# Step order of the layer plan, input load split over two queues, and the final norm and output stage shared between ScalarE and VectorE

A Trainium2 kernel in raw Bass, reviewed for correctness before it was run.

## The reference

~~~python
import math
import jax, jax.numpy as jnp
from jax import lax
import numpy as np
D_MODEL = 1024
BATCH = 1
SEQ = 512
DEPTH = 2
N_MEM = 256
EPS = 1e-6
MLA_HEADS = 8
MLA_Q_RANK = 384
MLA_KV_RANK = 256
MLA_NOPE = 64
MLA_ROPE = 32
MLA_V = 64
ROPE_BASE = 10000.0
Q_BLOCK = 128
HG_HEADS = 4
HG_KEY = 128
HG_VAL = 128
HG_CHUNK = 64
HG_KW = HG_HEADS * HG_KEY
HG_VW = HG_HEADS * HG_VAL
GM_GROUPS = 4
GM_GROUP_CH = 128
GM_CHUNK = 128
GM_WIDTH = GM_GROUPS * GM_GROUP_CH
X_HEADS = 4
X_HEAD_DIM = D_MODEL // X_HEADS
D_FF = -(-8 * D_MODEL // (3 * 256)) * 256
IN_SIZES = (MLA_Q_RANK, MLA_KV_RANK, MLA_ROPE,
            HG_KW, HG_KW, HG_VW, HG_VW,
            2 * GM_WIDTH,
            3 * D_MODEL)
IN_WIDTH = sum(IN_SIZES)
kernel_name = "hybrid_mla_hgrn2_gmlp_block"
def rms_norm(x, g):
    xf = x.astype(jnp.float32)
    y = xf * lax.rsqrt(jnp.mean(xf * xf, axis=-1, keepdims=True) + EPS)
    return (y * g.astype(jnp.float32)).astype(x.dtype)
def layer_norm(x, g, b):
    xf = x.astype(jnp.float32)
    mu = jnp.mean(xf, axis=-1, keepdims=True)
    var = jnp.mean(jnp.square(xf - mu), axis=-1, keepdims=True)
    y = (xf - mu) * lax.rsqrt(var + EPS)
    return (y * g.astype(jnp.float32) + b.astype(jnp.float32)).astype(x.dtype)
def split_sizes(z, sizes):
    out, start = [], 0
    for s in sizes:
        out.append(z[..., start:start + s])
        start += s
    return out
def apply_rope(x, cos, sin):
    xf = x.astype(jnp.float32)
    x1, x2 = jnp.split(xf, 2, axis=-1)
    y = jnp.concatenate([x1 * cos - x2 * sin, x1 * sin + x2 * cos], axis=-1)
    return y.astype(x.dtype)
def mla(c_q, c_kv, k_r, q_norm, w_uq, kv_norm, w_ukv, cos, sin):
    B, S, _ = c_q.shape
    q = (rms_norm(c_q, q_norm) @ w_uq).reshape(B, S, MLA_HEADS, MLA_NOPE + MLA_ROPE)
    q_nope, q_rope = q[..., :MLA_NOPE], q[..., MLA_NOPE:]
    q_rope = apply_rope(q_rope, cos[:, :, None, :], sin[:, :, None, :])
    kv = (rms_norm(c_kv, kv_norm) @ w_ukv).reshape(B, S, MLA_HEADS, MLA_NOPE + MLA_V)
    k_nope, v = kv[..., :MLA_NOPE], kv[..., MLA_NOPE:]
    k_rope = apply_rope(k_r, cos, sin)
    q = jnp.concatenate([q_nope, q_rope], axis=-1)
    k = jnp.concatenate([k_nope, jnp.broadcast_to(k_rope[:, :, None, :], (B, S, MLA_HEADS, MLA_ROPE))], axis=-1)
    scale = (MLA_NOPE + MLA_ROPE) ** -0.5
    nb = S // Q_BLOCK
    q_blocks = q.reshape(B, nb, Q_BLOCK, MLA_HEADS, MLA_NOPE + MLA_ROPE).transpose(1, 0, 2, 3, 4)
    key_idx = jnp.arange(S)
    def block(args):
        qb, bi = args
        s = jnp.einsum('bqhd,bkhd->bhqk', qb, k).astype(jnp.float32) * scale
        q_idx = bi * Q_BLOCK + jnp.arange(Q_BLOCK)
        mask = key_idx[None, :] <= q_idx[:, None]
        s = jnp.where(mask[None, None], s, jnp.finfo(jnp.float32).min)
        p = jax.nn.softmax(s, axis=-1).astype(v.dtype)
        return jnp.einsum('bhqk,bkhd->bqhd', p, v)
    o = lax.map(block, (q_blocks, jnp.arange(nb)))
    return o.transpose(1, 0, 2, 3, 4).reshape(B, S, MLA_HEADS * MLA_V)
def hgrn2(q_in, f_in, i_in, g_in, lb, head_norm):
    B, S, _ = q_in.shape
    dt = q_in.dtype
    f32 = jnp.float32
    lb = lb.reshape(HG_HEADS, HG_KEY).astype(f32)
    fr = f_in.reshape(B, S, HG_HEADS, HG_KEY).astype(f32)
    log_f = jnp.logaddexp(jnp.log(lb), jnp.log1p(-lb) + jax.nn.log_sigmoid(fr))
    k = (1.0 - lb) * jax.nn.sigmoid(-fr)
    q = jax.nn.silu(q_in.astype(f32)).reshape(B, S, HG_HEADS, HG_KEY)
    v = i_in.astype(f32).reshape(B, S, HG_HEADS, HG_VAL)
    nc = S // HG_CHUNK
    def to_chunks(t, d):
        return t.reshape(B, nc, HG_CHUNK, HG_HEADS, d).transpose(1, 0, 3, 2, 4)
    causal = jnp.tril(jnp.ones((HG_CHUNK, HG_CHUNK), dtype=bool))
    def step(state, xs):
        qc, kc, vc, lfc = xs
        b = jnp.cumsum(lfc, axis=2)
        o_inter = jnp.einsum('bhck,bhkv->bhcv', qc * jnp.exp(b), state)
        diff = b[:, :, :, None, :] - b[:, :, None, :, :]
        decay = jnp.exp(jnp.where(causal[None, None, :, :, None], diff, -jnp.inf))
        attn = jnp.einsum('bhtk,bhtsk,bhsk->bhts', qc, decay, kc)
        o = o_inter + jnp.einsum('bhts,bhsv->bhtv', attn, vc)
        b_last = b[:, :, -1:, :]
        new_state = jnp.exp(b_last[:, :, 0, :])[..., None] * state + \
            jnp.einsum('bhsk,bhsv->bhkv', kc * jnp.exp(b_last - b), vc)
        return new_state, o
    state0 = jnp.zeros((B, HG_HEADS, HG_KEY, HG_VAL), f32)
    _, o = lax.scan(step, state0, (to_chunks(q, HG_KEY), to_chunks(k, HG_KEY),
                                   to_chunks(v, HG_VAL), to_chunks(log_f, HG_KEY)))
    o = o.transpose(1, 0, 3, 2, 4).reshape(B, S, HG_HEADS, HG_VAL)
    g = g_in.astype(f32).reshape(B, S, HG_HEADS, HG_VAL)
    o = rms_norm(o, head_norm) * jax.nn.silu(g)
    return o.reshape(B, S, HG_VW).astype(dt)
def gmlp(uv_in, ln_g, ln_b, w_s, b_s):
    B, S, _ = uv_in.shape
    u, v = jnp.split(jax.nn.gelu(uv_in, approximate=False), 2, axis=-1)
    v = layer_norm(v, ln_g, ln_b)
    nc = S // GM_CHUNK
    v = v.reshape(B, nc, GM_CHUNK, GM_GROUPS, GM_GROUP_CH)
    w = w_s * jnp.tril(jnp.ones((GM_CHUNK, GM_CHUNK), w_s.dtype))[None]
    mixed = jnp.einsum('gts,bnsgc->bntgc', w, v) + b_s.T[None, None, :, :, None]
    return u * mixed.reshape(B, S, GM_WIDTH)
def cross_attn(h, m, w_q, w_kv, w_o):
    B, S, _ = h.shape
    q = (h @ w_q).reshape(B, S, X_HEADS, X_HEAD_DIM)
    kv = (m @ w_kv).reshape(B, m.shape[1], 2, X_HEADS, X_HEAD_DIM)
    k, v = kv[:, :, 0], kv[:, :, 1]
    s = jnp.einsum('bqhd,bkhd->bhqk', q, k).astype(jnp.float32) * (X_HEAD_DIM ** -0.5)
    p = jax.nn.softmax(s, axis=-1).astype(v.dtype)
    o = jnp.einsum('bhqk,bkhd->bqhd', p, v).reshape(B, S, D_MODEL)
    return o @ w_o
def setup_inputs(seed: int = 0) -> dict:
    key = jax.random.key(seed)
    ks = iter(jax.random.split(key, 40))
    f32 = jnp.float32
    def w(shape, fan_in):
        return jax.random.normal(next(ks), shape, f32) * fan_in ** -0.5
    def gain(shape):
        return 1.0 + 0.05 * jax.random.normal(next(ks), shape, f32)
    L = DEPTH
    x = jax.random.normal(next(ks), (BATCH, SEQ, D_MODEL), f32)
    mem = jax.random.normal(next(ks), (BATCH, N_MEM, D_MODEL), f32)
    offset = jax.random.randint(next(ks), (BATCH, 1), 0, 1024, dtype=jnp.int32)
    positions = offset + jnp.arange(SEQ, dtype=jnp.int32)[None, :]
    return {
        "x": x, "mem": mem, "positions": positions,
        "mix_norm": gain((L, D_MODEL)),
        "w_in": w((L, D_MODEL, IN_WIDTH), D_MODEL),
        "mla_q_norm": gain((L, MLA_Q_RANK)),
        "mla_w_uq": w((L, MLA_Q_RANK, MLA_HEADS * (MLA_NOPE + MLA_ROPE)), MLA_Q_RANK),
        "mla_kv_norm": gain((L, MLA_KV_RANK)),
        "mla_w_ukv": w((L, MLA_KV_RANK, MLA_HEADS * (MLA_NOPE + MLA_V)), MLA_KV_RANK),
        "hg_lower_bounds": 0.5 * jax.random.normal(next(ks), (L, HG_KW), f32),
        "hg_head_norm": gain((L, HG_VAL)),
        "gm_ln_g": gain((L, GM_WIDTH)),
        "gm_ln_b": 0.02 * jax.random.normal(next(ks), (L, GM_WIDTH), f32),
        "gm_w_s": w((L, GM_GROUPS, GM_CHUNK, GM_CHUNK), GM_CHUNK),
        "gm_b_s": 1.0 + 0.02 * jax.random.normal(next(ks), (L, GM_GROUPS, GM_CHUNK), f32),
        "w_branch_a": w((L, MLA_HEADS * MLA_V, D_MODEL), MLA_HEADS * MLA_V),
        "w_branch_b": w((L, HG_VW, D_MODEL), HG_VW),
        "w_branch_c": w((L, GM_WIDTH, D_MODEL), GM_WIDTH),
        "w_mix_out": w((L, D_MODEL, D_MODEL), D_MODEL),
        "xa_norm": gain((L, D_MODEL)),
        "mem_norm": gain((L, D_MODEL)),
        "xa_w_q": w((L, D_MODEL, D_MODEL), D_MODEL),
        "xa_w_kv": w((L, D_MODEL, 2 * D_MODEL), D_MODEL),
        "xa_w_o": w((L, D_MODEL, D_MODEL), D_MODEL),
        "ffn_norm": gain((L, D_MODEL)),
        "ffn_w_in": w((L, D_MODEL, 2 * D_FF), D_MODEL),
        "ffn_w_out": w((L, D_FF, D_MODEL), D_FF),
        "final_norm": gain((D_MODEL,)),
    }
def reference(x, mem, positions, mix_norm, w_in, mla_q_norm, mla_w_uq, mla_kv_norm, mla_w_ukv,
              hg_lower_bounds, hg_head_norm, gm_ln_g, gm_ln_b, gm_w_s, gm_b_s,
              w_branch_a, w_branch_b, w_branch_c, w_mix_out,
              xa_norm, mem_norm, xa_w_q, xa_w_kv, xa_w_o,
              ffn_norm, ffn_w_in, ffn_w_out, final_norm):
    inv_freq = ROPE_BASE ** (-jnp.arange(0, MLA_ROPE, 2, dtype=jnp.float32) / MLA_ROPE)
    ang = positions.astype(jnp.float32)[..., None] * inv_freq
    cos, sin = jnp.cos(ang), jnp.sin(ang)
    gamma = jax.nn.softmax(hg_lower_bounds.astype(jnp.float32), axis=0)
    cums = jnp.cumsum(gamma, axis=0)
    lower_bounds = cums - cums[0:1]
    for l in range(DEPTH):
        h = rms_norm(x, mix_norm[l])
        z = h @ w_in[l]
        c_q, c_kv, k_r, hq, hf, hi, hg, guv, gates = split_sizes(z, IN_SIZES)
        y_a = mla(c_q, c_kv, k_r, mla_q_norm[l], mla_w_uq[l], mla_kv_norm[l], mla_w_ukv[l], cos, sin) @ w_branch_a[l]
        y_b = hgrn2(hq, hf, hi, hg, lower_bounds[l], hg_head_norm[l]) @ w_branch_b[l]
        y_c = gmlp(guv, gm_ln_g[l], gm_ln_b[l], gm_w_s[l], gm_b_s[l]) @ w_branch_c[l]
        g_a, g_b, g_c = jnp.split(jax.nn.sigmoid(gates), 3, axis=-1)
        x = x + (g_a * y_a + g_b * y_b + g_c * y_c) @ w_mix_out[l]
        h = rms_norm(x, xa_norm[l])
        m = rms_norm(mem, mem_norm[l])
        x = x + cross_attn(h, m, xa_w_q[l], xa_w_kv[l], xa_w_o[l])
        h = rms_norm(x, ffn_norm[l])
        gt, up = jnp.split(h @ ffn_w_in[l], 2, axis=-1)
        x = x + (jax.nn.silu(gt) * up) @ ffn_w_out[l]
    return rms_norm(x, final_norm)
_drawn_inputs = setup_inputs
def setup_inputs(seed=0):
    import zlib
    import numpy as np
    out = dict(_drawn_inputs(seed))
    spreads = {}
    factors = {'mla_q_norm': 8.0,
     'mla_kv_norm': 6.441,
     'hg_lower_bounds': 12.187,
     'gm_ln_g': 3.35,
     'gm_ln_b': 8.0,
     'gm_b_s': 6.175,
     'xa_norm': 8.0,
     'mem_norm': 5.479}
    for name, (base, spread) in spreads.items():
        noise = np.random.default_rng([zlib.crc32(name.encode()), seed]).standard_normal(out[name].shape)
        drawn = base * np.exp(spread * noise) if base else spread * noise
        out[name] = __import__('jax').numpy.asarray(drawn.astype(out[name].dtype))
    for name, factor in factors.items():
        out[name] = (out[name] * factor).astype(out[name].dtype)
    return out
~~~

## The kernel before

This version passed the check below.

Parts that the change does not touch are left out, as marked.

~~~python
from contextlib import ExitStack
import numpy as np
import concourse.bass as bass
from concourse import mybir
F32 = mybir.dt.float32
F32R = mybir.dt.float32r
BF16 = mybir.dt.bfloat16
I32 = mybir.dt.int32
ALU = mybir.AluOpType
ACT = mybir.ActivationFunctionType
AX = mybir.AxisListType
P = 128
DM, T, L, NM = 1024, 512, 2, 256
EPS = 1e-6
KT = DM // P
TT = T // P
QR, KVR, NOPE, ROPE, VD, HA = 384, 256, 64, 32, 64, 8
HG, CH = 4, 64
NCH = T // CH
XH, XD = 4, 256
FF = 2816
FT = FF // P
O_CQ, O_CKV = 0, QR
O_KR = O_CKV + KVR
O_HQ = O_KR + ROPE
O_HF, O_HI, O_HG = O_HQ + 512, O_HQ + 1024, O_HQ + 1536
O_GU = O_HQ + 2048
O_GV = O_GU + 512
O_GATE = O_GV + 512
NEG = -1e30
VECS = [("mix_norm", 8, L), ("final_norm", 8, 1), ("xa_norm", 8, L), ("mem_norm", 8, L), ("ffn_norm", 8, L), ("mla_q_norm", 3, L),
        ("mla_kv_norm", 2, L), ("hg_head_norm", 1, L), ("gm_ln_g", 4, L), ("gm_ln_b", 4, L),
        ("hg_lower_bounds", 4, L)]
VROW, VCUR, VN = {}, {}, {}
# ... lines 35 to 39 left out
VROWS, VCOLS = _r, _c
LEVELS = [32, 16, 8, 4, 2, 1]
NL = len(LEVELS)
CUM, SUF = NL, NL + 1
C_ID, C_TRI, C_IDB, C_NEGB, C_SEG = 0, P, 2 * P, 5 * P // 2, 3 * P
C_MASK = C_SEG + (NL + 2) * P
C_FREQ = C_MASK + (NL + 1) * P
CCOLS = C_FREQ + 2
TABLES = 5
# ... lines 49 to 60 left out
        up_s, up_t = (s // h) % 2 == 1, (t // h) % 2 == 1
        c[:, C_SEG + n * P:C_SEG + (n + 1) * P] = same & ((up_t & up_s & (s <= t)) | (~up_t & ~up_s & (s > t)))
        c[:, C_MASK + n * P:C_MASK + (n + 1) * P] = same & ~up_s & up_t
    same = s // CH == t // CH
    c[:, C_SEG + CUM * P:C_SEG + (CUM + 1) * P] = same & (s <= t)
    c[:, C_SEG + SUF * P:C_SEG + (SUF + 1) * P] = same & (s > t)
    c[:, C_MASK + NL * P:C_MASK + (NL + 1) * P] = np.eye(P)
    freq = (10000.0 ** (-np.arange(0, ROPE, 2) / ROPE)).astype(np.float32)
    c[NOPE:NOPE + half, C_FREQ] = freq
    c[NOPE + half:NOPE + ROPE, C_FREQ] = freq
    c[NOPE:NOPE + half, C_FREQ + 1] = -1.0
    c[NOPE + half:NOPE + ROPE, C_FREQ + 1] = 1.0
    return c
def plan():
    u = lambda name, j=0: ("u", name, j)
    p = [u("gv", 0), ("norm", "mix"), ("angle", 0), u("gv", 1), ("lb",), u("gv", 2), ("angle", 1), u("gv", 3), u("hf", 0), ("gm_mean",)]
    p += [("gm_ws",), u("gu", 0), ("f_1", 0), ("angle", 2), u("gu", 1), ("gm_var",), ("f_2", 0), u("gu", 2), ("angle", 3), u("gu", 3)]
    p += [("gm_vt",), ("f_3", 0), ("angle", 4), u("hi", 0), ("sin",), ("gm_mix",), u("hq", 0), u("hg", 0), ("hg_vt", 0)]
    for h in range(HG):
        n = h + 1
        more = n < HG
        nxt = [u("hq", n), u("hf", n), u("hi", n), u("hg", n)] if more else [u("cq", 0), u("cq", 1), u("cq", 2), u("gate_b", 0)]
        p += [("hg_lf", h), u("gate_c", 2 * h)]
        p += [("hg_exp", h, 0), nxt[0], u("y_c", 2 * h), ("hg_attn", h, 0), u("gate_c", 2 * h + 1), ("hg_state", h, 0)]
        p += ([("hg_norm", h - 1)] if h else []) + [("hg_exp", h, 1), nxt[1], ("hg_out", h, 0)] + ([("hg_ob", h - 1)] if h else [])
        p += [u("y_c", 2 * h + 1)] + ([("f_1", n)] if more else [])
        p += [("hg_attn", h, 1), nxt[2], ("hg_state", h, 1)] + ([("f_2", n)] if more else []) + [nxt[3], ("hg_out", h, 1)]
        p += [("f_3", n), ("hg_vt", n)] if more else []
    p += [("cq_split",), u("ckv", 0), ("hg_norm", HG - 1), ("norm_q",), u("ckv", 1), ("hg_ob", HG - 1), u("kr"), u("q", 0), ("norm_kv",)]
    p += [("kr_rot",), u("k", 0), ("q_rot", 0), u("v"), u("gate_b", 1)]
    for h in range(HA):
        p += [("mla_s", h), u("y_b", h)]
        if h + 1 < HA:
            p += [u("q", h + 1), ("mla_t", h), u("k", h + 1), ("q_rot", h + 1), ("mla_v", h)]
            p += [u("gate_b", h + 2) if h + 2 < HA else u("gate_a", 0)]
        else:
            p += [u("gate_a", 1), ("mla_t", h), ("mla_v", h)]
    for j in range(8):
        p += ([u("gate_a", j)] if j > 1 else []) + ([("mem_1",)] if j == 4 else [("mem",)] if j == 6 else []) + [u("y_a", j)]
    p += [u("xk", 0), u("xk", 1)] + [u("mix", j) for j in range(8)]
    p += [u("xk", 2), u("xk", 3), ("norm", "xa"), u("xq", 0), u("xq", 1), ("x_s", 0), u("xq", 2), u("xq", 3), ("x_t", 0), ("x_s", 1)]
    p += [u("xk", 4), u("xk", 5)] + [u("xv", j) for j in range(4)] + [("x_t", 1), ("x_v", 0), u("xq", 4), u("xq", 5), ("x_s", 2)]
    p += [u("xk", 6), u("xk", 7), ("x_v", 1), u("xq", 6), ("x_t", 2), u("xq", 7), ("x_s", 3)]
    p += [u("xv", j) for j in range(4, 8)] + [("x_t", 3), ("x_v", 2), ("x_v", 3)]
    p += [u("xo", j) for j in range(8)]
    for j in range(FT):
        p += [u("fg", j)] + ([("norm", "ffn")] if j == 0 else []) + [u("fu", j)]
    p += [u("fo", j) for j in range(24)]
    return p
PLAN = plan()
READERS_PLAN = list(PLAN)
for _s in (("norm", "mix"), ("norm", "ffn")):
    _i = READERS_PLAN.index(_s)
    READERS_PLAN[_i - 1:_i + 1] = [_s, READERS_PLAN[_i - 1]]
UNITS = [s[1:] for s in PLAN if s[0] == "u"]
UNIT_AT = {s: n for n, s in enumerate(UNITS)}
NU = len(UNITS)
FO_KT = [8, 8, 6]
GATES = [u for u in UNITS if u[0][:5] == "gate_"]
GATE_AT = {u: i for i, u in enumerate(GATES)}
Y_OF = [("y_" + u[0][-1], u[1]) for u in GATES]
NS, NR = 4, 3
LEFT_OUT = UNIT_AT[("k", 4)]
PLACE = [n + (n >= LEFT_OUT) for n in range(NU)]
# ... lines 125 to 130 left out
P_OFF = [0, 128, 384, 768]
PT_OFF = [0, 512, 896, 1152]
# ... lines 133 to 150 left out
def build(nc, a, out, known):
# ... lines 152 to 155 left out
    with ExitStack() as ctx:
        sems = {}
        def sem(name):
            if name not in sems:
                sems[name] = ctx.enter_context(nc.semaphore(name))
# ... lines 161 to 203 left out
        TILE = 2048
# ... lines 205 to 232 left out
        RA, RB, RC = B0 + 8, B0 + 16, B0 + 24
# ... lines 234 to 241 left out
        W = RC + 8
# ... lines 243 to 296 left out
        xv = at("xv", RB, [P, 2, DM])
        xq = at("xq", RA, [P, KT, T])
        xoH = at("xoH", W, [P, KT, T], F32R)
        xoL = at("xoL", RA, [P, KT, T], F32R)
        xp = at("xp", B0, [P, 2, 4, NM])
        xpt = at("xpt", B0 + 4, [P, 2, 2, T])
        fH = at("fH", B0, [P, FT, T], F32R)
        fL = at("fL", W, [P, FT, T], F32R)
        seg = at("seg", W + 19, [P, (NL + 2) * P])
        pos = at("pos", W + 22, [P, T], I32)
        ang = at("ang", W + 23, [P, T])
        red, kk = (at("red0", W + 9, [P, T]), at("red1", W + 10, [P, T])), at("turns", W + 21, [P, T])
        rows = at("rows", W, [P, P])
        lbw = at("lbw", W + 0.25, [P, 8, L * 4])
        xin = at("xin", RA, [P, TT, DM])
        gain = at("gain", W + 22, [P, DM])
        otok = at("otok", W, [P, TT, DM])
        PS = ctx.enter_context(nc.psum_tensor("PS", [P, 8, 512], F32))
        def bank(*step):
            return PS[:, bank_of.get(step, 0), :]
        def col(name, j=0):
            return cur[:, VCUR[name] + j:VCUR[name] + j + 1]
        block = ctx.enter_context(nc.Block())
        def source(l, name, j):
            def cols(w, lo, n, k0=0, kt=None):
                rows_ = w.shape[1] if kt is None else kt * P
                return w[bass.ds(l, 1), k0:k0 + rows_, lo:lo + n].rearrange("o (k p) n -> p (o k) n", p=P)
            win = a["w_in"]
            at_in = {"gv": O_GV, "gu": O_GU, "hq": O_HQ, "hf": O_HF, "hi": O_HI, "hg": O_HG, "cq": O_CQ, "ckv": O_CKV,
                     "gate_a": O_GATE, "gate_b": O_GATE + DM, "gate_c": O_GATE + 2 * DM}
            if name in at_in:
# ... lines 328 to 336 left out
            if name == "mix":
                return cols(a["w_mix_out"], j * P, P)
            if name == "xk":
                return cols(a["xa_w_kv"], j * P, P)
            if name == "xv":
                return cols(a["xa_w_kv"], DM + (j // 4) * 512, 512, (j % 4) * 2 * P, 2)
            if name == "xq":
                return cols(a["xa_w_q"], j * P, P)
            if name == "xo":
                return cols(a["xa_w_o"], j * P, P)
            if name == "fg":
                return cols(a["ffn_w_in"], j * P, P)
            if name == "fu":
                return cols(a["ffn_w_in"], FF + j * P, P)
            return cols(a["ffn_w_out"], (j // 3) * P, P, sum(FO_KT[:j % 3]) * P, FO_KT[j % 3])
        per_slot = [sum(1 for q in PLACE if q % NR == s) for s in range(NR)]
        @block.sync
        def _(sp):
            starts("sync")
            for n in range(4):
                c = slice(n * DM // 4, (n + 1) * DM // 4)
                if n == 1:
                    sp.dma_start(rows[0:VROWS, :], a["vectors"]).then_inc(sem("vectors_in"), 16)
                sp.dma_start(xin[:, :, c], a["x"][0].rearrange("(i p) d -> p i d", p=P)[:, :, c]).then_inc(sem(f"x_in{n}"), 16)
            layers("sync")
            with sp.Fori(0, L) as l:
                for n, (name, j) in enumerate(UNITS):
                    kt, m = shape_of(name, j)
                    if PLACE[n] >= NR:
                        sp.wait_ge(*after(l, "lo", user(PLACE[n] - NR)))
                    else:
                        sp.wait_ge(*before(l, "lo", user(PLACE[n] - NR + NU + 1)))
                    if (name, j) == ("cq", 0):
                        sp.sem_inc(sem("cq_slot_free"), 1)
                    dst = raw[:, PLACE[n] % NR, 0:kt * m].rearrange("p (k n) -> p k n", k=kt)
                    if name == "v":
                        src = a["mla_w_ukv"][bass.ds(l, 1)].rearrange("o (k p) (h c) -> p (o k) h c", p=P, c=NOPE + VD)
                        dst = dst.rearrange("p k (h c) -> p k h c", c=VD)
                        for k in range(kt):
                            sp.dma_start(dst[:, k], src[:, k, :, NOPE:NOPE + VD]).then_inc(sem(f"raw_in{PLACE[n] % NR}"), 16)
                    else:
                        sp.dma_start(dst, source(l, name, j)).then_inc(sem(f"raw_in{PLACE[n] % NR}"), 16)
            ends("sync")
            sp.wait_ge(*after(None, "x_s", 3, 1))
            sp.dma_start(gain[:], a["final_norm"].rearrange("(o d) -> o d", o=1).broadcast_to([P, DM])).then_inc(sem("gain_in"), 16)
        n_v = UNIT_AT[("v", 0)]
        def raw_in(l, n):
            s = PLACE[n] % NR
            extra = 1 if PLACE[n_v] % NR == s else 0
            k = sum(1 for q in PLACE[:n + 1] if q % NR == s) + (1 if extra and n >= n_v else 0)
            return sem(f"raw_in{s}"), l * (16 * (per_slot[s] + extra)) + 16 * k
        @block.gpsimd
        def _(pool):
            starts("gpsimd")
            nc.gpsimd.memset(ones[:], 1.0).then_inc(*did("gpsimd", "ones"))
            for kt in range(KT - 1):
                pool.wait_ge(*after(None, "x0", kt))
                if kt >= 3:
                    pool.wait_ge(*after(None, "sqs", "start", kt - 2))
                nc.gpsimd.tensor_tensor(sqs[:] if kt == 0 else sq[:, kt % 2, :], xT[:, kt, :], xT[:, kt, :], ALU.mult)\
                    .then_inc(*did("gpsimd", "sq", "start", kt))
            layers("gpsimd")
            with pool.Fori(0, L) as l:
                for n, (name, j) in enumerate(UNITS):
                    kt, m = shape_of(name, j)
                    w = kt * m
                    pool.wait_ge(*after(l, "hi", n))
                    s, r = PLACE[n] % NS, PLACE[n] % NR
                    nc.gpsimd.tensor_tensor(wL[:, s, 0:w], raw[:, r, 0:w], wH[:, s, 0:w].bitcast(F32), ALU.subtract).then_inc(*did("gpsimd", "lo", n))
            ends("gpsimd")
        @block.tensor
        def _(pe):
# ... lines 409 to 423 left out
            for kt in range(KT):
                b = take(None, ("x_t", kt), ("x0", kt))
                if kt % 2 == 0:
                    pe.wait_ge(sem(f"x_in{kt // 2}"), 16)
                for i in range(TT):
                    last = nc.tensor.transpose(b[:, i * P:(i + 1) * P], xin[:, i, kt * P:(kt + 1) * P], ident[:])
                last.then_inc(*did("tensor", "x_t", kt))
                if kt == 0:
                    b = take(None, ("vecs_t",), ("vecs",))
                    pe.wait_ge(sem("vectors_in"), 16)
                    nc.tensor.transpose(b[:, 0:VROWS], rows[0:VROWS, :], ident[0:VROWS, 0:VROWS]).then_inc(*did("tensor", "vecs_t"))
            pe.wait_ge(*after(None, "x0", KT - 1))
            pe.wait_ge(*after(None, "vecs"))
            layers("tensor")
            def unit(l, name, j):
# ... lines 439 to 520 left out
            with pe.Fori(0, L) as l:
# ... lines 522 to 524 left out
                for step in PLAN:
# ... lines 526 to 657 left out
                    elif kind == "mla_t":
                        h = step[1]
                        for kb in range(TT):
                            o = take(l, ("mla_t", h, kb), ("pt", h, kb))
                            for i in range(kb, TT):
                                if kb == 0:
                                    pe.wait_ge(*after(l, "pn", h, i))
                                ins = nc.tensor.transpose(o[:, (i - kb) * P:(i - kb + 1) * P],
                                                          mp[:, P_OFF[i] + kb * P:P_OFF[i] + (kb + 1) * P], ident[:])
                            ins.then_inc(*did("tensor", "mla_t", h, kb))
                    elif kind == "mla_v":
                        h = step[1]
# ... lines 670 to 674 left out
                        for kb in range(TT):
                            pe.wait_ge(*after(l, "pt", h, kb))
                            n = (TT - kb) * P
                            ins = nc.tensor.matmul(oa_bank[r, kb * P:T], mv[:, kb, h * VD:(h + 1) * VD],
                                                   mpt[:, PT_OFF[kb]:PT_OFF[kb] + n], start=(kb == 0), stop=(kb == TT - 1))
                        ins.then_inc(*did("tensor", "mla_v", h))
                    elif kind == "mem":
                        for kt in range(KT):
# ... lines 683 to 691 left out
                    elif kind == "x_s":
                        h = step[1]
                        pe.wait_ge(*after(l, "ev", "xk", 2 * h + 1))
                        pe.wait_ge(*after(l, "sc", "xq", 2 * h + 1))
                        for b in range(2):
                            o = take(l, ("x_s", h, b), ("xp", h, 2 * b + 1))
                            for c in range(2):
                                i = 2 * b + c
                                for d in range(2):
                                    ins = nc.tensor.matmul(o[:, c * NM:(c + 1) * NM], xq[:, 2 * h + d, i * P:(i + 1) * P],
                                                           xk[:, 2 * h + d, :], start=(d == 0), stop=(d == 1))
                            ins.then_inc(*did("tensor", "x_s", h, b))
                    elif kind == "x_t":
                        h = step[1]
                        for kb in range(2):
                            o = take(l, ("x_t", h, kb), ("xpt", h, kb))
                            for i in range(TT):
                                if kb == 0:
                                    pe.wait_ge(*after(l, "xpn", h, i))
                                ins = nc.tensor.transpose(o[:, i * P:(i + 1) * P], xp[:, h % 2, i, kb * P:(kb + 1) * P], ident[:])
                            ins.then_inc(*did("tensor", "x_t", h, kb))
                    elif kind == "x_v":
                        h = step[1]
                        for d in range(2):
                            o = take(l, ("x_v", h, d), ("xo_lo", 2 * h + d))
                            for kb in range(2):
# ... lines 718 to 723 left out
                                ins = nc.tensor.matmul(o, xv[:, kb, c0:c0 + P], xpt[:, h % 2, kb, :], start=(kb == 0), stop=(kb == 1))
                            ins.then_inc(*did("tensor", "x_v", h, d))
                counted["last"] = dict(enumerate(readers))
                counted["pad"] = known.get("pad", -turn[0] % 7)
            ends("tensor")
            fresh[:] = [False] * 8
            readers[:] = [last_reader.get(b) for b in range(8)]
            for i, g in [(0, 0), (1, 0), (2, 0), (3, 0), (0, 1), (1, 1), (2, 1), (3, 1)]:
                if (i, g) == (TT - 1, 1):
                    o = take(None, ("nrm", "final"), ("std", "final"), keep=True)
                    pe.wait_ge(*after(None, "sqs", "final"))
                    for q in range(TT):
                        ins = nc.tensor.matmul(o[:, q:q + 1], sqs[:, q * P:(q + 1) * P], ones[:, 0:1], start=True, stop=True)
                    ins.then_inc(*did("tensor", "nrm", "final"))
                o = take(None, ("out_t", i, g), ("otok", i, g))
                pe.wait_ge(*after(None, "ev", "fo", 4 * g + 3))
                for k in range(4):
                    ins = nc.tensor.transpose(o[:, k * P:(k + 1) * P], xT[:, 4 * g + k, i * P:(i + 1) * P], ident[:])
                ins.then_inc(*did("tensor", "out_t", i, g))
        @block.scalar
        def _(act):
            starts("scalar")
            act.dma_start(ident[:], a["consts"][:, C_ID:C_ID + P]).then_inc(sem("ident_in"), 16)
            def high(l, which, j, gain_):
                nc.scalar.activation(hH[:, j, :], xT[:, j, :], ACT.Copy, scale=gain_).then_inc(*did("scalar", "h_hi", which, j))
            def square_of(l, which, j):
                nc.scalar.activation(sqs[:] if j == 0 else sq[:, j % 2, :], xT[:, j, :], ACT.Square)\
                    .then_inc(*did("scalar", "sq", which, j))
            for kt in range(KT):
                act.wait_ge(*after(None, "x_t", kt))
                nc.scalar.activation(xT[:, kt, :], bank("x_t", kt), ACT.Copy).then_inc(*did("scalar", "x0", kt))
                if kt == KT - 1:
                    continue
                if kt == 0:
                    act.wait_ge(*after(None, "vecs"))
                act.wait_ge(*own(None, "scalar"))
                high(None, "start", kt, vecs[:, VROW["mix_norm"] + kt:VROW["mix_norm"] + kt + 1])
            for t, c0 in ((tri[:], C_TRI), (freq, C_FREQ), (mask[:].rearrange("p n t -> p (n t)"), C_MASK),
                          (identB[:].bitcast(F32), C_IDB), (negB[:].bitcast(F32), C_NEGB)):
                act.dma_start(t, a["consts"][:, c0:c0 + t.shape[-1]]).then_inc(sem("tables_in"), 16)
            layers("scalar")
            def split(l, n):
# ... lines 766 to 771 left out
                else:
                    act.wait_ge(*before(l, "u", *UNITS[user(PLACE[n] - NS + NU + 1)]))
                nc.scalar.activation(wH[:, PLACE[n] % NS, 0:w], raw[:, PLACE[n] % NR, 0:w], ACT.Copy).then_inc(*did("scalar", "hi", n))
            def residual(l, j, which, last_unit):
                act.wait_ge(*after(l, "ev", last_unit, j))
# ... lines 777 to 780 left out
            def root(l, which):
                act.wait_ge(*after(l, "nrm", which))
                nc.scalar.activation(rh[:], bank("nrm", which), ACT.Sqrt, scale=1.0 / DM, bias=EPS).then_inc(*did("scalar", "std", which))
            with act.Fori(0, L) as l:
                for n in range(NS):
# ... lines 786 to 790 left out
                act.dma_start(gbs[:].rearrange("p g t -> p (g t)"),
                              a["gm_b_s"].rearrange("l g t -> l (g t)")[bass.ds(l, 1), :].broadcast_to([P, T]))\
                    .then_inc(sem("gbs_in"), 16)
                act.dma_start(pos[NOPE:NOPE + ROPE, :], a["positions"].broadcast_to([ROPE, T])).then_inc(sem("pos_in"), 16)
                act.dma_start(seg[:], a["consts"][:, C_SEG:C_SEG + (NL + 2) * P]).then_inc(sem("seg_in"), 16)
                for step in READERS_PLAN:
                    kind = step[0]
                    if kind == "u":
# ... lines 799 to 811 left out
                        elif name == "hf":
                            act.wait_ge(*after(l, "sc", name, j))
                            nc.scalar.activation(t0[:], t2[:], ACT.Abs).then_inc(*did("scalar", "f_abs", j))
                            act.wait_ge(*own(l, "scalar"))
                            nc.scalar.activation(t0[:], t0[:], ACT.Exp, scale=-1.0).then_inc(*did("scalar", "f_exp", j))
                            act.wait_ge(*own(l, "scalar"))
                            nc.scalar.activation(t1[:], t0[:], ACT.Ln, bias=1.0).then_inc(*did("scalar", "f_ln", j))
# ... lines 819 to 822 left out
                        elif name in ("cq", "ckv"):
# ... lines 824 to 827 left out
                            else:
                                s_ = ytmp[:] if j == 0 else csq[:]
                                if j == 0:
                                    act.wait_ge(*after(l, "norm_q_sum"))
                                    act.wait_ge(*after(l, "ev", "y_c", 7))
                            nc.scalar.activation(s_, src, ACT.Square).then_inc(*did("scalar", "ev", name, j))
                            if name == "ckv":
                                nc.scalar.activation(ckH[:, j, :], src, ACT.Copy, scale=col("mla_kv_norm", j)).then_inc(*did("scalar", "ckv_hi", j))
                        elif name == "k":
                            if j < 2:
                                act.wait_ge(*after(l, "kr_roped"))
                                nc.scalar.activation(mk[64:96, j % 2, :], kro[64:96, :], ACT.Copy).then_inc(*did("scalar", "k_rope", j))
                        elif name == "v":
                            for i in range(TT):
                                act.wait_ge(*after(l, "u", name, i))
                                if i == 0:
                                    act.wait_ge(*after(l, "rkt_r"))
                                nc.scalar.activation(mv[:, i, :], bank("u", name, i), ACT.Copy, scale=rkt[:, i:i + 1]).then_inc(*did("scalar", "ev", name, i))
                        elif name == "xk":
                            act.wait_ge(*after(l, *me))
# ... lines 848 to 944 left out
                    elif kind == "hg_norm":
                        h = step[1]
                        act.wait_ge(*after(l, "hg_norm", h))
                        nc.scalar.activation(rstd[:], bank("hg_norm", h), ACT.Sqrt, scale=1.0 / P, bias=EPS).then_inc(*did("scalar", "o_std", h))
                    elif kind == "hg_ob":
                        h = step[1]
                        act.wait_ge(*after(l, "o_n3", h))
                        nc.scalar.activation(obH[:, h, :], onrm[:], ACT.Copy).then_inc(*did("scalar", "ob_hi", h))
                    elif kind in ("kr_rot", "q_rot"):
                        if kind == "kr_rot":
# ... lines 955 to 964 left out
                    elif kind == "cq_split":
                        act.wait_ge(*after(l, "hg_out", HG - 1, 1))
                        for k in range(QR // P):
                            nc.scalar.activation(cqH[:, k, :], cq[:, k, 0, :], ACT.Copy, scale=col("mla_q_norm", k)).then_inc(*did("scalar", "cq_hi", k))
                    elif kind in ("norm_q", "norm_kv"):
                        act.wait_ge(*after(l, kind))
# ... lines 971 to 987 left out
                    elif kind == "mla_t":
                        h = step[1]
                        if h:
                            act.wait_ge(*after(l, "mla_v", h - 1))
                        for kb in (0, 2):
                            n = (TT - kb) * P
                            act.wait_ge(*after(l, "mla_t", h, kb))
                            nc.scalar.activation(mpt[:, PT_OFF[kb]:PT_OFF[kb] + n], bank("mla_t", h, kb)[:, 0:n], ACT.Copy)\
                                .then_inc(*did("scalar", "pt", h, kb))
                    elif kind == "mla_v" and step[1] % 2 == 1:
                        c = step[1] // 2
                        act.wait_ge(*after(l, "mla_v", step[1]))
                        nc.scalar.activation(oaH[:, c, :], bank("mla_v", c), ACT.Copy).then_inc(*did("scalar", "oa_hi", c))
                        if c == 3:
                            act.dma_start(mt[:], a["mem"][0].rearrange("(i p) d -> p i d", p=P)).then_inc(sem("mem_in"), 16)
                    elif kind == "mem_1":
                        for i in range(2):
# ... lines 1005 to 1007 left out
                            act.wait_ge(*own(l, "scalar"))
                        nc.scalar.activation(mst[:, 2:4], mst[:, 0:2], ACT.Sqrt, scale=1.0 / DM, bias=EPS).then_inc(*did("scalar", "m_std"))
                    elif kind == "mem":
                        for k in range(KT):
                            act.wait_ge(*after(l, "m_t", k // 2))
                            nc.scalar.activation(mH[:, k, :], bank("m_t", k // 2)[:, (k % 2) * NM:(k % 2 + 1) * NM], ACT.Copy,
                                                 scale=col("mem_norm", k)).then_inc(*did("scalar", "m_hi", k))
                    elif kind == "x_s":
                        h = step[1]
                        act.wait_ge(*after(l, "xp_max", h))
                        if h >= 2:
                            act.wait_ge(*after(l, "x_t", h - 2, 1))
                        for i in range(TT):
                            nc.scalar.activation(xp[:, h % 2, i, :], bank("x_s", h, i // 2)[:, (i % 2) * NM:(i % 2 + 1) * NM], ACT.Exp,
                                                 scale=float(XD) ** -0.5, bias=smx[:, h % 2, 1, i:i + 1],
                                                 accum_out=smx[:, h % 2, 2, i:i + 1]).then_inc(*did("scalar", "xp", h, i))
                    elif kind == "x_t":
                        h = step[1]
                        if h >= 2:
                            act.wait_ge(*after(l, "x_v", h - 2, 1))
                        act.wait_ge(*after(l, "x_t", h, 0))
                        nc.scalar.activation(xpt[:, h % 2, 0, :], bank("x_t", h, 0), ACT.Copy).then_inc(*did("scalar", "xpt", h, 0))
                    elif kind == "x_v":
                        h = step[1]
                        for d in range(2):
                            act.wait_ge(*after(l, "x_v", h, d))
                            nc.scalar.activation(xoH[:, 2 * h + d, :], bank("x_v", h, d), ACT.Copy).then_inc(*did("scalar", "xo_hi", 2 * h + d))
                    if kind == "u" and step[1] == "y_a":
                        j = step[2]
                        act.wait_ge(*after(l, "acc", "y_a", j))
                        nc.scalar.activation(mgH[:, j, :], acc[:, j, :], ACT.Copy).then_inc(*did("scalar", "mg_hi", j))
                    if kind == "u" and step[1] == "fu":
                        j = step[2]
                        act.wait_ge(*after(l, "ev", "fu", j))
                        nc.scalar.activation(fH[:, j, :], fm[:, j % 2, :], ACT.Copy).then_inc(*did("scalar", "f_hi", j))
            ends("scalar")
            act.wait_ge(*after(None, "ev", "fo", KT - 1))
            nc.scalar.activation(sq[:, (KT - 1) % 2, :], xT[:, KT - 1, :], ACT.Square).then_inc(*did("scalar", "sq", "final"))
            act.wait_ge(*after(None, "nrm", "final"))
            nc.scalar.activation(rft, bank("nrm", "final")[:, 0:TT], ACT.Sqrt, scale=1.0 / DM, bias=EPS)\
                .then_inc(*did("scalar", "std", "final"))
            for i in range(TT):
                act.wait_ge(*after(None, "otok", i, 1))
                act.dma_start(out[0, i * P:(i + 1) * P, :], otok[:, i, :]).then_inc(sem("out_stored"), 16)
            act.wait_ge(sem("out_stored"), 16 * TT)
        @block.vector
        def _(dve):
            starts("vector")
            V = nc.vector
            dve.wait_ge(*after(None, "vecs_t"))
            V.tensor_copy(vecs[:, 0:VROWS], bank("vecs_t")[:, 0:VROWS]).then_inc(*did("vector", "vecs"))
            dve.wait_ge(*after(None, "vecs"))
            V.tensor_copy(cur[:, VCUR["mix_norm"]:VCUR["mix_norm"] + KT], vecs[:, VROW["mix_norm"]:VROW["mix_norm"] + KT])\
                .then_inc(*did("vector", "cur", "start"))
            def low_x(l, which, j, hi, gain_):
                dve.wait_ge(*after(l, "h_hi", hi, j))
                V.scalar_tensor_tensor(out=hL[:, j, :], in0=xT[:, j, :], scalar=gain_, in1=hH[:, j, :].bitcast(F32),
                                       op0=ALU.mult, op1=ALU.subtract)\
                    .then_inc(*((sem("mix_h_ready"), 1) if which == "mix" else did("vector", "h_lo", which, j)))
            def add_square(l, which, j, sq_of, last=False):
                if j < 1:
                    return
                dve.wait_ge(*after(l, "sq", sq_of, j))
                dve.wait_ge(*own(l, "vector"))
                V.tensor_tensor(sqs[:], sqs[:], sq[:, j % 2, :], ALU.add).then_inc(
                    *(did("vector", "sqs", which) if last else did("vector", "sqs", which, j)))
            for kt in range(KT - 1):
# ... lines 1075 to 1085 left out
            def mean_sum(l, k):
                dve.wait_ge(*after(l, "ev", "gv", k))
                dve.wait_ge(*own(l, "vector"))
                V.tensor_tensor(gsum[:], gv[:, 0, :] if k == 1 else gsum[:], gv[:, k, :], ALU.add).then_inc(
                    *(did("vector", "gm_mean_sum") if k == 3 else did("vector", "gm_ms", k)))
            def normed(l, me, dst, src, scale):
                V.tensor_tensor(dst, src, scale, ALU.mult).then_inc(*did("vector", *me))
            def low(l, dst, src, hi, waits, *step):
                dve.wait_ge(*after(l, *waits))
                V.tensor_tensor(dst, src, hi.bitcast(F32), ALU.subtract).then_inc(*did("vector", *step))
            def angle_op(k):
                r = slice(NOPE, NOPE + ROPE)
# ... lines 1098 to 1116 left out
            with dve.Fori(0, L) as l:
# ... lines 1118 to 1124 left out
                for step in READERS_PLAN:
                    kind = step[0]
                    if kind == "norm":
                        which = step[1]
                        dve.wait_ge(*after(l, "std", which))
                        V.reciprocal(rh[:], rh[:]).then_inc(*did("vector", "rstd", which))
                    elif kind == "lb":
                        R = VROW["hg_lower_bounds"]
                        lay = lambda t, k: t[:, 4 * k:4 * k + 4]
                        raw_lb = vecs[:, R:R + 4 * L]
                        top = lbw[:, 7, 0:4]
                        dve.wait_ge(*after(None, "vecs"))
                        V.tensor_copy(top, lay(raw_lb, 0)).then_inc(*did("vector", "lb_t"))
                        for k in range(1, L):
# ... lines 1139 to 1401 left out
                    elif kind == "u":
# ... lines 1403 to 1415 left out
                        elif name == "hi":
                            dve.wait_ge(*after(l, *step))
                            if j:
                                dve.wait_ge(*after(l, "hg_vt", j - 1))
                            normed(l, ("sc", name, j), hvT[:], b, rh[:])
                        elif name in ("hq", "hg"):
# ... lines 1422 to 1484 left out
                        elif name == "fu":
                            dve.wait_ge(*after(l, *step))
                            dve.wait_ge(*own(l, "vector"))
                            normed(l, ("sc", name, j), fm[:, j % 2, :], b, rh[:])
                            dve.wait_ge(*after(l, "ev", "fg", j))
                            dve.wait_ge(*own(l, "vector"))
                            V.tensor_tensor(fm[:, j % 2, :], fm[:, j % 2, :], gate[:, j % 2, :], ALU.mult).then_inc(*did("vector", "ev", "fu", j))
                            for k in ([j - 1] if j else []) + ([FT - 1] if j == FT - 1 else []):
                                low(l, fL[:, k, :], fm[:, k % 2, :], fH[:, k, :], ("f_hi", k), "f_lo", k)
            ends("vector")
            dve.wait_ge(*after(None, "sq", "final"))
            dve.wait_ge(*own(None, "vector"))
            V.tensor_tensor(sqs[:], sqs[:], sq[:, (KT - 1) % 2, :], ALU.add).then_inc(*did("vector", "sqs", "final"))
            dve.wait_ge(*after(None, "std", "final"))
            V.reciprocal(rft, rft).then_inc(*did("vector", "rstd", "final"))
            dve.wait_ge(sem("gain_in"), 16)
            dve.wait_ge(*own(None, "vector"))
            for i in range(TT):
                for g in range(2):
                    c = slice(g * 512, (g + 1) * 512)
                    dve.wait_ge(*after(None, "out_t", i, g))
                    V.scalar_tensor_tensor(out=otok[:, i, c], in0=bank("out_t", i, g), scalar=rft[:, i:i + 1], in1=gain[:, c],
                                           op0=ALU.mult, op1=ALU.mult).then_inc(*did("vector", "otok", i, g))
    return counted
def kernel(**inputs):
    import concourse.bacc as bacc
    from concourse.bass_utils import run_bass_kernel_spmd
    arrays = {name: np.ascontiguousarray(v) for name, v in inputs.items()}
    arrays["consts"] = constants()
    arrays["vectors"] = np.concatenate([arrays[name].reshape(-1, P) for name, _, _ in VECS])
    known = {}
    for _ in range(3):
        nc = bacc.Bacc("TRN2", target_bir_lowering=False, num_devices=1, dynamic_dma_scratch_size=1024)
        a = {name: nc.dram_tensor("in_" + name, v.shape, mybir.dt.from_np(v.dtype), kind="ExternalInput").ap()
             for name, v in arrays.items()}
        out = nc.dram_tensor("out", (1, T, DM), F32, kind="ExternalOutput").ap()
        known = build(nc, a, out, known)
    r = run_bass_kernel_spmd(nc, [{"in_" + name: v for name, v in arrays.items()}], core_ids=[0])
    return r.results[0]["out"]
~~~

## The change

The change moves steps of the plan that are not weight units, mostly later, past independent weight units, so that TensorE has work while ScalarE and VectorE prepare the gMLP, MLA and cross-attention operands. Half of the x load now goes out on the ScalarE DMA queue so that it is issued alongside the sync queue's half. At the tail the final gain is folded into `xT` in place as a per-partition scale, which removes the broadcast `gain` tile. The output halves are then scaled by the reciprocal rms on ScalarE and VectorE in parallel.

~~~diff
--- before.py
+++ after.py
@@ -72,11 +72,11 @@
     c[NOPE + half:NOPE + ROPE, C_FREQ + 1] = 1.0
     return c
 def plan():
     u = lambda name, j=0: ("u", name, j)
-    p = [u("gv", 0), ("norm", "mix"), ("angle", 0), u("gv", 1), ("lb",), u("gv", 2), ("angle", 1), u("gv", 3), u("hf", 0), ("gm_mean",)]
-    p += [("gm_ws",), u("gu", 0), ("f_1", 0), ("angle", 2), u("gu", 1), ("gm_var",), ("f_2", 0), u("gu", 2), ("angle", 3), u("gu", 3)]
-    p += [("gm_vt",), ("f_3", 0), ("angle", 4), u("hi", 0), ("sin",), ("gm_mix",), u("hq", 0), u("hg", 0), ("hg_vt", 0)]
+    p = [u("gv", 0), ("norm", "mix"), ("angle", 0), u("gv", 1), ("lb",), u("gv", 2), ("angle", 1), u("gv", 3), u("hf", 0), ("gm_ws",)]
+    p += [u("gu", 0), ("gm_mean",), ("f_1", 0), ("angle", 2), u("gu", 1), ("f_2", 0), u("gu", 2), ("gm_var",), ("angle", 3), u("gu", 3)]
+    p += [("f_3", 0), u("hi", 0), ("gm_vt",), ("angle", 4), u("hq", 0), ("sin",), ("gm_mix",), u("hg", 0), ("hg_vt", 0)]
     for h in range(HG):
         n = h + 1
         more = n < HG
         nxt = [u("hq", n), u("hf", n), u("hi", n), u("hg", n)] if more else [u("cq", 0), u("cq", 1), u("cq", 2), u("gate_b", 0)]
@@ -90,19 +90,19 @@
     p += [("kr_rot",), u("k", 0), ("q_rot", 0), u("v"), u("gate_b", 1)]
     for h in range(HA):
         p += [("mla_s", h), u("y_b", h)]
         if h + 1 < HA:
-            p += [u("q", h + 1), ("mla_t", h), u("k", h + 1), ("q_rot", h + 1), ("mla_v", h)]
-            p += [u("gate_b", h + 2) if h + 2 < HA else u("gate_a", 0)]
+            p += [u("q", h + 1), ("mla_t", h), u("k", h + 1), ("q_rot", h + 1)]
+            p += [u("gate_b", h + 2) if h + 2 < HA else u("gate_a", 0), ("mla_v", h)]
         else:
             p += [u("gate_a", 1), ("mla_t", h), ("mla_v", h)]
     for j in range(8):
         p += ([u("gate_a", j)] if j > 1 else []) + ([("mem_1",)] if j == 4 else [("mem",)] if j == 6 else []) + [u("y_a", j)]
     p += [u("xk", 0), u("xk", 1)] + [u("mix", j) for j in range(8)]
-    p += [u("xk", 2), u("xk", 3), ("norm", "xa"), u("xq", 0), u("xq", 1), ("x_s", 0), u("xq", 2), u("xq", 3), ("x_t", 0), ("x_s", 1)]
-    p += [u("xk", 4), u("xk", 5)] + [u("xv", j) for j in range(4)] + [("x_t", 1), ("x_v", 0), u("xq", 4), u("xq", 5), ("x_s", 2)]
-    p += [u("xk", 6), u("xk", 7), ("x_v", 1), u("xq", 6), ("x_t", 2), u("xq", 7), ("x_s", 3)]
-    p += [u("xv", j) for j in range(4, 8)] + [("x_t", 3), ("x_v", 2), ("x_v", 3)]
+    p += [u("xk", 2), u("xk", 3), ("norm", "xa"), u("xq", 0), u("xq", 1), u("xq", 2), ("x_s", 0), u("xq", 3), u("xk", 4)]
+    p += [("x_s", 1), ("x_t", 0), u("xk", 5)] + [u("xv", j) for j in range(4)] + [("x_t", 1), u("xq", 4), ("x_v", 0)]
+    p += [u("xq", 5), u("xk", 6), ("x_s", 2), ("x_v", 1), u("xk", 7), u("xq", 6), ("x_t", 2), u("xq", 7), u("xv", 4), ("x_s", 3)]
+    p += [u("xv", 5), u("xv", 6), u("xv", 7), ("x_t", 3), ("x_v", 2), ("x_v", 3)]
     p += [u("xo", j) for j in range(8)]
     for j in range(FT):
         p += [u("fg", j)] + ([("norm", "ffn")] if j == 0 else []) + [u("fu", j)]
     p += [u("fo", j) for j in range(24)]
@@ -308,9 +308,8 @@
         red, kk = (at("red0", W + 9, [P, T]), at("red1", W + 10, [P, T])), at("turns", W + 21, [P, T])
         rows = at("rows", W, [P, P])
         lbw = at("lbw", W + 0.25, [P, 8, L * 4])
         xin = at("xin", RA, [P, TT, DM])
-        gain = at("gain", W + 22, [P, DM])
         otok = at("otok", W, [P, TT, DM])
         PS = ctx.enter_context(nc.psum_tensor("PS", [P, 8, 512], F32))
         def bank(*step):
             return PS[:, bank_of.get(step, 0), :]
@@ -348,17 +347,18 @@
                 return cols(a["ffn_w_in"], j * P, P)
             if name == "fu":
                 return cols(a["ffn_w_in"], FF + j * P, P)
             return cols(a["ffn_w_out"], (j // 3) * P, P, sum(FO_KT[:j % 3]) * P, FO_KT[j % 3])
+        def quarter(n):
+            c = slice(n * DM // 4, (n + 1) * DM // 4)
+            return xin[:, :, c], a["x"][0].rearrange("(i p) d -> p i d", p=P)[:, :, c]
         per_slot = [sum(1 for q in PLACE if q % NR == s) for s in range(NR)]
         @block.sync
         def _(sp):
             starts("sync")
-            for n in range(4):
-                c = slice(n * DM // 4, (n + 1) * DM // 4)
-                if n == 1:
-                    sp.dma_start(rows[0:VROWS, :], a["vectors"]).then_inc(sem("vectors_in"), 16)
-                sp.dma_start(xin[:, :, c], a["x"][0].rearrange("(i p) d -> p i d", p=P)[:, :, c]).then_inc(sem(f"x_in{n}"), 16)
+            sp.dma_start(*quarter(0)).then_inc(sem("x_in0"), 16)
+            sp.dma_start(rows[0:VROWS, :], a["vectors"]).then_inc(sem("vectors_in"), 16)
+            sp.dma_start(*quarter(1)).then_inc(sem("x_in1"), 16)
             layers("sync")
             with sp.Fori(0, L) as l:
                 for n, (name, j) in enumerate(UNITS):
                     kt, m = shape_of(name, j)
@@ -376,10 +376,8 @@
                             sp.dma_start(dst[:, k], src[:, k, :, NOPE:NOPE + VD]).then_inc(sem(f"raw_in{PLACE[n] % NR}"), 16)
                     else:
                         sp.dma_start(dst, source(l, name, j)).then_inc(sem(f"raw_in{PLACE[n] % NR}"), 16)
             ends("sync")
-            sp.wait_ge(*after(None, "x_s", 3, 1))
-            sp.dma_start(gain[:], a["final_norm"].rearrange("(o d) -> o d", o=1).broadcast_to([P, DM])).then_inc(sem("gain_in"), 16)
         n_v = UNIT_AT[("v", 0)]
         def raw_in(l, n):
             s = PLACE[n] % NR
             extra = 1 if PLACE[n_v] % NR == s else 0
@@ -735,16 +733,18 @@
                     for q in range(TT):
                         ins = nc.tensor.matmul(o[:, q:q + 1], sqs[:, q * P:(q + 1) * P], ones[:, 0:1], start=True, stop=True)
                     ins.then_inc(*did("tensor", "nrm", "final"))
                 o = take(None, ("out_t", i, g), ("otok", i, g))
-                pe.wait_ge(*after(None, "ev", "fo", 4 * g + 3))
+                pe.wait_ge(*after(None, "final_g", 4 * g + 3))
                 for k in range(4):
                     ins = nc.tensor.transpose(o[:, k * P:(k + 1) * P], xT[:, 4 * g + k, i * P:(i + 1) * P], ident[:])
                 ins.then_inc(*did("tensor", "out_t", i, g))
         @block.scalar
         def _(act):
             starts("scalar")
             act.dma_start(ident[:], a["consts"][:, C_ID:C_ID + P]).then_inc(sem("ident_in"), 16)
+            act.dma_start(*quarter(2)).then_inc(sem("x_in2"), 16)
+            act.dma_start(*quarter(3)).then_inc(sem("x_in3"), 16)
             def high(l, which, j, gain_):
                 nc.scalar.activation(hH[:, j, :], xT[:, j, :], ACT.Copy, scale=gain_).then_inc(*did("scalar", "h_hi", which, j))
             def square_of(l, which, j):
                 nc.scalar.activation(sqs[:] if j == 0 else sq[:, j % 2, :], xT[:, j, :], ACT.Square)\
@@ -1040,14 +1040,23 @@
                         j = step[2]
                         act.wait_ge(*after(l, "ev", "fu", j))
                         nc.scalar.activation(fH[:, j, :], fm[:, j % 2, :], ACT.Copy).then_inc(*did("scalar", "f_hi", j))
             ends("scalar")
-            act.wait_ge(*after(None, "ev", "fo", KT - 1))
-            nc.scalar.activation(sq[:, (KT - 1) % 2, :], xT[:, KT - 1, :], ACT.Square).then_inc(*did("scalar", "sq", "final"))
+            for kt in range(KT):
+                act.wait_ge(*after(None, "ev", "fo", KT - 1) if kt == KT - 1 else after(None, "h_lo", "mix", kt))
+                if kt == KT - 1:
+                    nc.scalar.activation(sq[:, kt % 2, :], xT[:, kt, :], ACT.Square).then_inc(*did("scalar", "sq", "final"))
+                nc.scalar.activation(xT[:, kt, :], xT[:, kt, :], ACT.Copy, scale=vecs[:, VROW["final_norm"] + kt:VROW["final_norm"] + kt + 1])\
+                    .then_inc(*did("scalar", "final_g", kt))
             act.wait_ge(*after(None, "nrm", "final"))
             nc.scalar.activation(rft, bank("nrm", "final")[:, 0:TT], ACT.Sqrt, scale=1.0 / DM, bias=EPS)\
                 .then_inc(*did("scalar", "std", "final"))
+            act.wait_ge(*after(None, "rstd", "final"))
             for i in range(TT):
+                act.wait_ge(*after(None, "out_t", i, 0))
+                nc.scalar.activation(otok[:, i, 0:512], bank("out_t", i, 0), ACT.Copy, scale=rft[:, i:i + 1]).then_inc(*did("scalar", "otok", i, 0))
+            for i in range(TT):
+                act.wait_ge(*after(None, "otok", i, 0))
                 act.wait_ge(*after(None, "otok", i, 1))
                 act.dma_start(out[0, i * P:(i + 1) * P, :], otok[:, i, :]).then_inc(sem("out_stored"), 16)
             act.wait_ge(sem("out_stored"), 16 * TT)
         @block.vector
@@ -1496,16 +1505,12 @@
             dve.wait_ge(*own(None, "vector"))
             V.tensor_tensor(sqs[:], sqs[:], sq[:, (KT - 1) % 2, :], ALU.add).then_inc(*did("vector", "sqs", "final"))
             dve.wait_ge(*after(None, "std", "final"))
             V.reciprocal(rft, rft).then_inc(*did("vector", "rstd", "final"))
-            dve.wait_ge(sem("gain_in"), 16)
             dve.wait_ge(*own(None, "vector"))
             for i in range(TT):
-                for g in range(2):
-                    c = slice(g * 512, (g + 1) * 512)
-                    dve.wait_ge(*after(None, "out_t", i, g))
-                    V.scalar_tensor_tensor(out=otok[:, i, c], in0=bank("out_t", i, g), scalar=rft[:, i:i + 1], in1=gain[:, c],
-                                           op0=ALU.mult, op1=ALU.mult).then_inc(*did("vector", "otok", i, g))
+                dve.wait_ge(*after(None, "out_t", i, 1))
+                V.tensor_scalar(otok[:, i, 512:DM], bank("out_t", i, 1), rft[:, i:i + 1], None, ALU.mult).then_inc(*did("vector", "otok", i, 1))
     return counted
 def kernel(**inputs):
     import concourse.bacc as bacc
     from concourse.bass_utils import run_bass_kernel_spmd
~~~

## The check

The check is the build for the chip, then a run in the instruction-level simulator with its race detector on. The run must end, and the outputs must be finite and agree with the reference within bounds. The ways it can end:

A. it passes
B. a data race: two accesses to the same memory (SBUF, PSUM or DRAM) that nothing orders, a PSUM bank conflict among them
C. a semaphore race: a wait that different increments can meet, or an increment or clear that is not ordered with a wait and can change what the wait sees
D. deadlock or hang: instructions wait on each other for ever, whether the build finds the cycle, the simulator stops, or the run times out
E. NaN or inf turns up in an output or on the way
F. wrong values: finite, but they differ from the reference by more than the check allows
G. a read of memory that was never written or still holds another tile's data, or an access out of bounds
H. the build refuses the kernel: no space, an operand or instruction that the hardware rules do not allow, or a check of the builder such as low-precision accumulation
I. the chip stops the program with an error

## The review, before the run

**In-place `final_g` on `xT` (riskiest).** ScalarE overwrites `xT[:, kt, :]`. The earlier users in the layer loop are VectorE's residual add, VectorE's `low_x` read, and ScalarE's own `high` and `Square`.
- For kt=7 the code waits on `("ev", "fo", KT - 1)`. The visible start path stops its h work at kt=6, which fits chunk 7 being finished at the start of the next layer. No `low_x` read of it should then follow the loop.
- For kt=0..6 the order rests on `after(None, "h_lo", "mix", kt)`. In `low_x` the "mix" case increments `sem("mix_h_ready")` and never calls `did`. The wait is right only if `after` maps this name to that semaphore and treats None as "after the last layer".
- With 7 increments before the loop and 8 per layer, the total is 7 + 2·8 = 23. The waits should therefore be 17..23. Values of 9..15, or a zero default, would leave chunk 6 unordered against VectorE. The earlier `ev fo` waits already cover the lower chunks.
- `after` is not shown. This place deserves the least trust.

**Same-engine order at kt=7.** `Square` reads `xT[7]` and the next ACTIVATE rewrites it without an `own` wait. This is write-after-read, not the stale-read case. The square is taken before the gain, so the rms is of the unscaled x.

**Gain layout.** `vecs[:, VROW["final_norm"] + kt]` holds `final_norm[kt*128+p]`, which matches `xT[p, kt, t]`. The same `Copy` with a `[P,1]` scale is already used by `high` at the start.

**Tail banks and deadlock.**
- Seven `out_t` takes come before `nrm final`, which is taken with `keep=True`. With seven rotating banks, `(3,1)` reuses the bank of `(0,0)` and waits for `otok 0 0`, now on ScalarE.
- That copy needs `rstd final`, then `std`, then `nrm`. TensorE issues `nrm` before `(3,1)`, so no cycle forms.
- `sq final` precedes `final_g 7`, so `sqs final` cannot block either.
- ScalarE reads g=0 banks and VectorE reads g=1 banks. The Trainium skill's PSUM page makes bank × quadrant the collision unit, so the two are apart, except `(0,0)` and `(3,1)`, which share a bank and are ordered by TensorE's wait on `otok 0 0`.

**`rft` and `otok`.** ScalarE waits on `("rstd", "final")` and VectorE has `own`. The store waits on both halves. `otok` overlays `fL`, but every writer is behind an `out_t`, which follows all fo matmuls on TensorE.

**x load.** Each quarter keeps its own semaphore and 16 increments. TensorE still waits on `x_in{kt // 2}`. Nothing reads `xin` earlier.

**Unit order.** Extracting the units from old and new `plan()` gives the same sequence of 203. `PLACE`, the raw, hi and lo slots, `per_slot` and `LEFT_OUT` are therefore unchanged; NU+1 = 204 divides by both 3 and 4. The number of bank takes should not change either, so `pad` should hold.

**Cross-attention.**
- x_s 1 has xk 2,3 and xq 2,3; x_s 2 has xk 5 and xq 5; x_s 3 has xk 7 and xq 7.
- `xp[h%2]`: x_t 0 precedes x_s 2, and x_t 1 precedes x_s 3.
- `xpt[h%2]`: x_v 0 precedes x_t 2, and x_v 1 precedes x_t 3.
- `xoL` overlays `xq` tile for tile, and x_v h follows x_s h.
- x_s 3 now falls inside the xv 4..7 accumulation. It should take two other banks, well short of a full rotation, so the open group survives.

**MLA.** `mla_v h` still precedes `mla_s h+1` and `mla_t h+1`. The `mpt` wait on `mla_v h-1` is satisfiable.

**gMLP, rope and HGRN start.** Step dependencies hold: mean, var, vt, mix; ws before mix; f_1..f_3 keep their places among the units. However, `hi 0` now precedes `gm_vt`, and `hq 0` precedes `sin`. If `hvT` or the hq buffer overlays `gv` or `red0`/`red1` (W+9, W+10), the old order hid that. The layout is not shown.

**Numerics.** The multiplications are only reordered in fp32, which is harmless.

The visible protocol is consistent, and the chosen waits match the structure of the h computation. The remaining doubt lies in unseen helpers and overlays.

A 0.54, B 0.23, C 0.03, D 0.06, E 0.01, F 0.04, G 0.02, H 0.06, I 0.01

Forecast: A

## The result

The version failed with a data race.

~~~text
RaceCondition: Single-core race (core 0)
WRITE(xT_49) without proper synchronization with prior op READ(xT_49) which is DVE instruction #1637, but this WRITE is only synchronized with DVE instructions through #1636.
Prior Instruction I-16484 : DVE TensorScalarPtr wait:S[scalar_done]>=R[DVE_tmp_16481] out=[dt.float32r@hL_51_set+2560:[[4096, 128], [1, 512]]] in=[dt.float32@xT_49_set+2560:[[4096, 128], [1, 512]], dt.float32@cur_65_set+5:[[80, 128], [1, 1]], dt.float32@hH_50_set+2560:[[4096, 128], [1, 512]]] op0=AluOpType.mult reverse0=False op1=AluOpType.subtract reverse1=False apply_transpose=False is_tensor_scalar_addr=False is_scalar_tensor_tensor=True is_tensor_tensor_scan=False negate_second_output=False  update:S[mix_h_ready]++1
Current Instruction I-12820 : ACT Activation wait:S[tensor_done]>=1 out=[dt.float32@xT_49_set+2560:[[4096, 128], [1, 512]]] in=[dt.float32@xT_49_set+2560:[[4096, 128], [1, 512]], 0, dt.float32@vecs_64_set+21:[[128, 128], [1, 1]], 0] func=ActivationFunctionType.Copy  update:S[scalar_done]++1
~~~

## The repair

A later version passed the same check. Against the failing version:

~~~diff
--- before.py
+++ after.py
@@ -1036,19 +1036,19 @@
                         j = step[2]
                         act.wait_ge(*after(l, "acc", "y_a", j))
                         nc.scalar.activation(mgH[:, j, :], acc[:, j, :], ACT.Copy).then_inc(*did("scalar", "mg_hi", j))
                     if kind == "u" and step[1] == "fu":
                         j = step[2]
                         act.wait_ge(*after(l, "ev", "fu", j))
                         nc.scalar.activation(fH[:, j, :], fm[:, j % 2, :], ACT.Copy).then_inc(*did("scalar", "f_hi", j))
             ends("scalar")
             for kt in range(KT):
-                act.wait_ge(*after(None, "ev", "fo", KT - 1) if kt == KT - 1 else after(None, "h_lo", "mix", kt))
+                act.wait_ge(*after(None, "ev", "fo", KT - 1) if kt == KT - 1 else (sem("mix_h_ready"), L * KT + kt + 1))
                 if kt == KT - 1:
                     nc.scalar.activation(sq[:, kt % 2, :], xT[:, kt, :], ACT.Square).then_inc(*did("scalar", "sq", "final"))
                 nc.scalar.activation(xT[:, kt, :], xT[:, kt, :], ACT.Copy, scale=vecs[:, VROW["final_norm"] + kt:VROW["final_norm"] + kt + 1])\
                     .then_inc(*did("scalar", "final_g", kt))
             act.wait_ge(*after(None, "nrm", "final"))
             nc.scalar.activation(rft, bank("nrm", "final")[:, 0:TT], ACT.Sqrt, scale=1.0 / DM, bias=EPS)\
                 .then_inc(*did("scalar", "std", "final"))
             act.wait_ge(*after(None, "rstd", "final"))
             for i in range(TT):
~~~

## Why

**Where it happens.** The tool's offsets identify the accesses. Each `xT` chunk is 512 elements wide, so `xT_49_set+2560` is chunk 2560 / 512 = 5. The gain operand agrees: `mix_norm` takes rows 0..15 of `vecs`, so `final_norm` starts at row 16, and `vecs_64_set+21` is row 16 + 5. The write is the new in-place ACTIVATE marked `did("scalar", "final_g", kt)` at kt = 5. The earlier read is the VectorE `scalar_tensor_tensor` in `low_x`, with `in0=xT[:, j, :]` and j = 5. It is the "mix" variant, because it updates `S[mix_h_ready]`.

**The fault.** The line meant to order the two is `after(None, "h_lo", "mix", kt)`. The producer signals as `(sem("mix_h_ready"), 1) if which == "mix" else did("vector", "h_lo", which, j)`. In the "mix" case the conditional never calls `did`, so no printed line records a step named `("h_lo", "mix", j)`.

The tool shows what the wait became. A `wait_ge` issued just before an instruction is printed on that instruction: the `low_x` instruction carries its `h_hi` wait as `S[scalar_done]`. The ACTIVATE carries `wait:S[tensor_done]>=1`. That semaphore belongs to TensorE, not VectorE, and it reaches one when TensorE's first counted step completes, long before the tail. The wait therefore does not order the write after VectorE's read.

The value looks like a placeholder returned for a name with no record. The kernel is built three times with `known`, so lookups must tolerate missing names, and this name is missing in every build. The body of `after` is left out, so this part is inferred.

**Why chunk 5 first.** "through #1636" against a read at #1637 means ScalarE's knowledge of VectorE ended one instruction short. That fits its furthest-reaching in-loop wait on VectorE being the `ev fo` of chunk 6, with VectorE's lagged `low_x` of chunk 5 next. Earlier waits then cover chunks 0..4. The lines that would confirm this are left out. Chunk 6 is read later still, and its wait fails the same way, so it was probably uncovered too (not run). Chunk 7 takes the other branch, `("ev", "fo", KT - 1)`.

**The repair.** Its only changed line is the wait, now `(sem("mix_h_ready"), L * KT + kt + 1)`. For kt = 0..6 the values are 17..23. The start loop runs over `range(KT - 1)`; with one increment per pass that is 7, and 8 more per layer makes 7 + 2·8 = 23. The calls themselves are in left-out lines; the repair, which waits for up to 23, ran to the end. Count 16 covers everything through chunk 7 of the second layer, and 17..23 are chunks 0..6 from the last trip. For kt = 5 the wait is 22, and the increment that reaches it comes from the very instruction that reads the chunk.

This cures the race rather than silencing it: the write now really follows the read. The plan reorder, the split x load, the folded gain and the split output are untouched, and they are in the version that passed.

**Not settled.** The evidence does not settle the exact fallback rule in `after`, or which step #1636 is.

## On a chip

The two engines run unsynchronised, so the overlap could happen on a chip. The victim, though, is only the last trip's `hL` chunk, prepared for a layer that does not exist, and no printed line after the loop reads `hL`. By the code shown, the output should survive and the checker alone objects; no chip run is shown.

## The review in hindsight

The review named the cause and then chose A. It wrote that the "mix" case "increments `sem("mix_h_ready")` and never calls `did`" and that the wait "is right only if `after` maps this name to that semaphore". It listed "a zero default" among the failures and called the place the least trustworthy. It then concluded that the "visible protocol is consistent", which assumed the very mapping it had just questioned.

The body of `after` is left out, but the printed code leaned against that mapping. Where both the increment through `sem(...)` and the wait are printed, the wait goes through `sem(...)` too: `x_in`, `vectors_in`, `out_stored`, and `gain_in` in the version before. The other printed `after` calls whose producer is also printed name a step that the producer records with `did`. Missing names are plausibly tolerated, since `known` starts empty and `bank` uses `bank_of.get(step, 0)`.

It also wrote that "The earlier `ev fo` waits already cover the lower chunks" and left only chunk 6 exposed. The race was reported on chunk 5. ScalarE's in-loop waits were assumed to cover VectorE's `low_x` of chunk 5, though a wait on the residual add of chunk 6 covers it only if `low_x` 5 comes earlier in VectorE's stream.

Its count of 7 + 2·8 = 23, with waits of 17..23, is exactly the repair.

## What to carry to other kernels

When a new wait names a step, find the increment that signals it and check that the producer records that name on the branch actually taken. Where a producer signals only a dedicated semaphore, check that the wait goes through that semaphore, or through a later signal known to follow the producer's completion; if the semaphore is not cleared, its count is cumulative over all loop trips. Where waits are looked up by name and missing names are tolerated, a wrong name can become a wait that is met too early, and the build need not complain. An in-place overwrite after a loop must also be ordered after reads whose results nobody uses.
